# A change to a kernel

A Trainium2 kernel in raw Bass. Each change is traced through the code before it is run; then its result is given, and at the end why.

## The inputs

From the reference program:

~~~python
D_MODEL = 1024
BATCH = 1
SEQ = 256
DEPTH = 1
HEAD_DIM = 64
SB_HEADS = 8
MB_HEADS = 8
SB_WIDTH = SB_HEADS * HEAD_DIM
MB_WIDTH = MB_HEADS * HEAD_DIM
SB_QBLOCK = 128
MB_BLOCK = 256
MB_TOPK = 3
MB_QCHUNK = 64
REL_BUCKETS = 32
REL_MAX_DIST = 128
IN_WIDTH = 3 * SB_WIDTH + 3 * MB_WIDTH + 2 * D_MODEL
N_EXPERTS = 64
N_GROUPS = 8
TOPK_GROUPS = 4
TOPK_EXPERTS = 8
EXPERT_FF = 256
SHARED_FF = 256
ROUTED_SCALE = 2.5
MOE_ROW_BLOCK = 256
N_MOD = 6
EPS = 1e-6
NEG = -1e30
D_CONV = D_MODEL
CONV_WIDTH = 3
MLA_HEADS = 8
QK_NOPE = 128
QK_ROPE = 64
V_HEAD = 128
Q_LORA = 256
KV_LORA = 128
ROPE_THETA = 10000.0
Q_BLOCK = 128
MEM_LEN = 256
MEM_HEADS = 4
MEM_HEAD_DIM = D_MODEL // MEM_HEADS
N_EXPERTS_2 = 16
EXPERT_FF_2 = 1024
CAPACITY_FACTOR = 2
IN_COLS = 3 * D_CONV + Q_LORA + KV_LORA + QK_ROPE + 2 * D_MODEL
_drawn_inputs = setup_inputs
def setup_inputs(seed=0):
    out = dict(first_inputs(seed))
    for name, value in second_inputs(seed + 1).items():
        if name != "x":
            out[name + "_2"] = value
    return out
def setup_inputs(seed=0):
    import zlib
    import numpy as np
    out = dict(_drawn_inputs(seed))
    spreads = {}
    factors = {'norm_mix_g_2': 2.917,
     'conv_b_2': 4.249,
     'q_norm_g_2': 8.0,
     'kv_norm_g_2': 8.0,
     'b_gate_2': 8.0,
     'norm_mem_g_2': 8.0,
     'norm_memkv_g_2': 8.0,
     'norm_moe_g_2': 10.209,
     'norm_final_g_2': 8.031}
    for name, (base, spread) in spreads.items():
        noise = np.random.default_rng([zlib.crc32(name.encode()), seed]).standard_normal(out[name].shape)
        drawn = base * np.exp(spread * noise) if base else spread * noise
        out[name] = __import__('jax').numpy.asarray(drawn.astype(out[name].dtype))
    for name, factor in factors.items():
        out[name] = (out[name] * factor).astype(out[name].dtype)
    return out
~~~

## The kernel

This version passes the check below. Parts that the changes do not touch are left out, as marked.

~~~python
import math
from contextlib import ExitStack
import numpy as np
import concourse.bass as bass
from concourse import mybir
F32 = mybir.dt.float32
I32 = mybir.dt.int32
ALU = mybir.AluOpType
ACT = mybir.ActivationFunctionType
AX = mybir.AxisListType.X
P = 128
D = 1024
KT = D // P
T = 256
TT = T // P
EPS = 1e-6
NEG = -1e30
HEADS = 8
HD = 64
E1, FF1, SLOTS1 = 64, 256, 64
GROUPS, TOPK = 8, 8
PAIRS_PER_TURN = 2
TURNS1 = E1 // (2 * PAIRS_PER_TURN)
EXTRA = T * TOPK // SLOTS1
ITEMS = E1 + EXTRA + 4
FAR = 1.0e6
E2, FF2, CAP2 = 16, 1024, 32
TURNS2 = E2 // 4
MLA_NOPE, MLA_ROPE, MLA_V = 128, 64, 128
QL, KVL = 256, 128
MEMH = 4
RING, SLOT = 6, 4096
BANKS = 7
PAD = 383
VEC = {}
# ... lines 36 to 43 left out
C_WIDTH = 770
R_COS, R_SIN, R_PERM, R_WIDTH = 0, 256, 512, 640
# ... lines 46 to 49 left out
    before = (r[:, None] < r[None, :]).astype(np.float32)
# ... lines 51 to 57 left out
    half = MLA_ROPE // 2
# ... lines 59 to 74 left out
ADA_FIRST, ADA = 4, 12
IN_A = {}
CHUNKS_A = [("w_ada", 512 * _j, 512, 8) for _j in range(ADA_FIRST)] + [("w_mem_kv_2", 512 * _j, 512, 8) for _j in range(4)]
# ... lines 78 to 83 left out
CHUNKS_B = [("w_in_2", 3072, 448, 8), ("w_in_2", 0, 512, 8), ("w_in_2", 512, 512, 8), ("w_uq_2", 0, 1536, 2), ("w_ukv_2", 0, 2048, 1)]
# ... lines 85 to 87 left out
NA, NB = len(CHUNKS_A), len(CHUNKS_B)
JOBS = ["vec"] + [f"memT{j}" for j in range(4)] + [f"xT{j}" for j in range(4)] + ["ms0", "ms1"]
# ... lines 90 to 124 left out
AT = {name: (n % BANKS, n // BANKS) for n, name in enumerate(JOBS)}
# ... lines 126 to 128 left out
def last_uses(names):
    return list({AT[n][0]: n for n in names}.values())
def build(nc, a, out):
    ctx = ExitStack()
    with ctx:
        def sb(name, shape, dt=F32):
            return ctx.enter_context(nc.sbuf_tensor(name, shape, dt))
        def sem(name):
            return ctx.enter_context(nc.semaphore(name))
        ring = sb("ring", [P, RING, SLOT])
        NBUF, BUF = 13, KT * T
        arena = sb("arena", [P, NBUF * BUF])
        cst = sb("constants", [P, C_WIDTH])
        vec = sb("vectors", [P, 256])
        mod = sb("mod", [P, 48])
        items = sb("items", [P, 2, TT, ITEMS])
        small = sb("small", [P, 192])
        rbias = sb("router_bias_rows", [P, E1])
        tab_i = sb("item_table", [1, 64], I32)
        psum = ctx.enter_context(nc.psum_tensor("psum", [P, 8, 512], F32))
        bias_dram = nc.dram_tensor("bias_rows", (HEADS, P, PAD), F32, kind="Internal").ap()
        def buf(i, n=BUF, off=0):
            return arena[:, i * BUF + off:i * BUF + off + n]
        def tiles(i, n=KT):
            return buf(i, n * T).rearrange("p (k t) -> p k t", t=T)
        ident = cst[:, C_ID:C_ID + P]
        before = cst[:, C_BEFORE:C_BEFORE + P]
        after = cst[:, C_AFTER:C_AFTER + P]
        ones = cst[:, C_ONES:C_ONES + P]
        mask3 = cst[:, C_BEFORE:C_BEFORE + 3 * P]
        iota = cst[:, C_IOTA:C_IOTA + P]
        xT, hT = tiles(0), tiles(1)
        QK = tiles(2, 16)
        V1 = buf(4).rearrange("p (t f) -> p t f", t=TT)
        G1 = tiles(5, 16)
        OT = tiles(7)
# ... lines 165 to 187 left out
        def rstd_of(n):
            return buf(8, T, (n % 2) * T)
        gs = small[:, 8:24]
        wr1 = buf(10, KT * E1).rearrange("p (k e) -> p k e", k=KT)
        hN = buf(2).rearrange("p (t f) -> p t f", t=TT)
        xg = [buf(3, KT * P, i * KT * P).rearrange("p (k c) -> p k c", k=KT) for i in range(2)]
        shg_s, sha = tiles(4, 2), buf(4, 512, 512).rearrange("p (k t) -> p k t", t=T)
        rt = buf(7)
        Pg = buf(5, TT * P, 0).rearrange("p (t c) -> p t c", t=TT)
        Pw = buf(5, TT * P, 256).rearrange("p (t c) -> p t c", t=TT)
        PwT = [buf(5, T, 512 + i * T) for i in range(2)]
        gu_s = buf(5, 512, 1024)
        sil_s = buf(5, 256, 1536)
        aT1 = buf(5, 256, 1792)
        y_s = buf(6, D, 0)
        gates = tiles(2, 16)
        xcT, gbT = tiles(4), tiles(5)
# ... lines 205 to 223 left out
        def vcol(name, k):
            table, off = (VEC, 0) if name in VEC else (VEC2, P)
            return vec[:, off + table[name][0] + k:off + table[name][0] + k + 1]
        def vcols(name):
            table, off = (VEC, 0) if name in VEC else (VEC2, P)
            return vec[:, off + table[name][0]:off + table[name][0] + table[name][1]]
# ... lines 230 to 235 left out
        used_a, used_b = sem("chunks_used_a"), sem("chunks_used_b")
# ... lines 237 to 248 left out
        act_func = sem("act_value_ready")
        sh_ready, route_ready = sem("shared_hidden_ready"), sem("routing_step_ready")
        table_ready = sem("item_table_ready")
        p_ready, gathered, g_copied = sem("onehot_ready"), sem("gathered"), sem("gather_copied")
        gu_copied, turned, sil_ready, aT_ready = sem("gu_copied"), sem("gu_transposed"), sem("silu_ready"), sem("hidden_ready")
        y_done, y0_copied, y1_copied, pwT_done, pwT_copied, scattered = (
            sem(n) for n in ("y_done", "y0_copied", "y1_copied", "weights_transposed", "weights_copied", "scattered"))
        acc_ready, acc_read = sem("accumulators_ready"), sem("accumulators_read")
        q_scaled, rope_done, conv_ready = sem("low_rank_normed"), sem("rotated"), sem("convolved")
        p2_ready, gathered2, g2_copied, pwT2_done, pwT2_copied, gu2_copied, turned2, sil2_ready, aT2_ready, y20_copied, y21_copied, scattered2 = (
# ... lines 259 to 261 left out
        def bank(name):
            return psum[:, AT[name][0], :]
        def full(eng, name):
            eng.wait_ge(bank_full[AT[name][0]], AT[name][1] + 1)
            return bank(name)
        def evacuated(eng, name):
            eng.wait_ge(bank_free[AT[name][0]], AT[name][1] + 1)
        def frees(ins, name):
            ins.then_inc(bank_free[AT[name][0]], 1)
        def slot_a(n):
            return ring[:, n % RING, :]
        def slot_b(n):
            return ring[:, (NA + n) % RING, :]
        CA = {c: n for n, c in enumerate(CHUNKS_A)}
        CB = {c: n for n, c in enumerate(CHUNKS_B)}
        @block.sync
        def _(sp):
            def load(ap, spec, done):
                name, c0, cols, k = spec
                if name == "shared_gu":
                    half = ap.rearrange("p (g k f) -> p g k f", g=2, k=KT)
                    sp.dma_start(half[:, 0], a["w_gate_sh"][0].rearrange("(k p) f -> p k f", p=P)).then_inc(done, 16)
                    sp.dma_start(half[:, 1], a["w_up_sh"][0].rearrange("(k p) f -> p k f", p=P)).then_inc(done, 16)
                else:
                    sp.dma_start(ap[:, 0:k * cols].rearrange("p (k c) -> p k c", k=k),
                                 a[name][0, :, c0:c0 + cols].rearrange("(k p) c -> p k c", p=P)).then_inc(done, 16)
# ... lines 288 to 345 left out
        PIECES_A = [2 if c[0] == "shared_gu" else 1 for c in CHUNKS_A]
        TURN1_SUM = [2, 2, 2, 2, 2, 2]
        def arrived_a(eng, n):
            eng.wait_ge(load_a[n % RING], 16 * sum(PIECES_A[m] for m in range(n % RING, n + 1, RING)))
        def arrived_moe1(eng, i, c):
            s = (NA + c) % RING
            base = sum(PIECES_A[m] for m in range(s, NA, RING))
            eng.wait_ge(load_a[s], i * 32 + 16 * (base + 2))
        def arrived_b(eng, n):
            s = (NA + n) % RING
            eng.wait_ge(load_b[s], 16 * (n // RING + 1))
        def arrived_moe2(eng, i, c):
            s = (NA + NB + c) % RING
            base = len([m for m in range(NB) if (NA + m) % RING == s])
            pieces = [2] * 16 + [4] * 8
            mine = [m for m in range(24) if (NA + NB + m) % RING == s]
            eng.wait_ge(load_b[s], i * (16 * sum(pieces[m] for m in mine)) + 16 * (base + sum(pieces[m] for m in mine if m <= c)))
# ... lines 363 to 380 left out
        def _(act):
            A = nc.scalar.activation
            def copy_out(name, dst, src=None):
                src = full(act, name) if src is None else src
                frees(A(dst, src, ACT.Copy), name)
# ... lines 386 to 404 left out
            def rms_act(n):
                act.wait_ge(mean_ready, n + 1)
                A(rstd_of(n), rstd_of(n), ACT.Ln).then_inc(act_step, 1)
                act.wait_ge(act_step, n + 1)
                A(rstd_of(n), rstd_of(n), ACT.Exp, scale=-0.5).then_inc(rstd_ready, 1)
            rms_act(0)
            rms_act(1)
            def ada_copy(n):
                if n >= 2:
                    act.wait_ge(mod_full, n - 1)
                copy_out(f"ada{n}", ada_rows[n % 2])
# ... lines 416 to 471 left out
            for q in range(4):
                A(G1[:, 4 * q:4 * q + 4, :], G1[:, 4 * q:4 * q + 4, :], ACT.Exp, scale=-1.0).then_inc(gates_exp, 1)
            rms_act(2)
            for k in range(KT):
# ... lines 476 to 478 left out
            act.wait_ge(route_ready, 1)
            A(rt[:, 0:P], rt[:, 0:P], ACT.Exp, scale=-1.0).then_inc(act_func, 1)
            for j in range(4):
                nm = f"hN{j}"
                if j == 0:
                    evacuated(act, "out3")
                t, half = j // 2, j % 2
                dst = hN[:, t, :].rearrange("p (k c) -> p c k", k=KT)[:, 64 * half:64 * half + 64, :]
                frees(A(dst, full(act, nm).rearrange("p (c k) -> p c k", k=KT), ACT.Copy), nm)
            frees(A(shg_s, full(act, "shg").rearrange("p (k t) -> p k t", t=T), ACT.Silu), "shg")
            act.wait_ge(table_ready, 1)
            extra = act.value_load(tab_i[0:1, 32:33], min_val=0, max_val=EXTRA // 4)
            turns1 = act.snap(extra + TURNS1)
            with act.Fori(0, turns1) as i:
                for j in range(PAIRS_PER_TURN):
                    act.wait_ge(used_a, i * 6 + (NA + 3 * j + 2))
                    A(gu_s, psum[:, 5, :], ACT.Copy).then_inc(gu_copied, 1)
                    act.wait_ge(turned, i * 2 + (j + 1))
                    act.wait_ge(aT_ready, i * 2 + (j + 1))
                    A(sil_s, psum[:, 6, 0:256], ACT.Silu).then_inc(sil_ready, 1)
                    act.wait_ge(y_done, i * 4 + (2 * j + 1))
                    act.wait_ge(scattered, i * 2 + (j + 1))
                    A(y_s[:, 0:512], psum[:, 7, :], ACT.Copy).then_inc(y0_copied, 1)
            rms_act(3)
            rms_act(4)
            for nm, dst in (("cq", low[:, 0:2, :]), ("ckv", low[:, 2:4, :])):
# ... lines 505 to 509 left out
            act.wait_ge(act_func, 10)
            A(rstd_lo, rstd_lo, ACT.Exp, scale=-0.5).then_inc(act_func, 1)
            for j in range(2, 4):
                copy_out(f"xc{j}", xcT[:, 2 * j:2 * j + 2, :], full(act, f"xc{j}").rearrange("p (k t) -> p k t", t=T))
# ... lines 514 to 533 left out
                def fill(n):
                    nm = f"fill{n}"
                    if n < 4:
                        copy_out(nm, gbT[:, 2 * n:2 * n + 2, :], full(act, nm).rearrange("p (k t) -> p k t", t=T))
                    elif n >= 8:
                        ps = full(act, nm)
                        for t in range(2):
                            m = 2 * (n - 8) + t
                            ins = A(gates[:, m, :], ps[:, t * T:(t + 1) * T], ACT.Exp, scale=-1.0,
                                    bias=small[:, 32 + m:33 + m])
                        frees(ins, nm)
# ... lines 545 to 590 left out
        def _(dve):
            V = nc.vector
            steps = [0]
            def step(ins):
                ins.then_inc(dve_step, 1)
                steps[0] += 1
                return steps[0]
            def after_step(n=None):
                dve.wait_ge(dve_step, steps[0] if n is None else n)
# ... lines 600 to 614 left out
            def squares(n, src, sqb):
                V.tensor_tensor(sqb[:, 0:4, :], src[:, 0:4, :], src[:, 0:4, :], ALU.mult).then_inc(squares_ready, 1)
                V.tensor_tensor(sqb[:, 4:8, :], src[:, 4:8, :], src[:, 4:8, :], ALU.mult).then_inc(squares_ready, 1)
            def mean(n):
                name = f"ms{n}"
                ps = full(dve, name)
                frees(V.tensor_scalar(rstd_of(n), ps[:, 0:T], 1.0 / D, EPS, ALU.mult, ALU.add), name)
                evacuated(dve, name)
                dve.sem_inc(mean_ready, 1)
            def scaled(n, dst, src, gain):
                dve.wait_ge(rstd_ready, n + 1)
                for k in range(KT):
                    ins = V.scalar_tensor_tensor(dst[:, k, :], src[:, k, :], gain(k), rstd_of(n), ALU.mult, ALU.mult)
                return ins
# ... lines 629 to 637 left out
            NF = 4 * ADA_FIRST
# ... lines 639 to 708 left out
            for j in range(4):
# ... lines 710 to 715 left out
                V.tensor_tensor(merged[:, 2 * j:2 * j + 2, :], merged[:, 2 * j:2 * j + 2, :], G1[:, 8 + 2 * j:10 + 2 * j, :],
                                ALU.add).then_inc(merged_ready, 1)
            def residual(name, m0, gate):
                ps = full(dve, name)
                for t in range(2):
                    ins = V.scalar_tensor_tensor(xT[:, m0 + t, :], ps[:, t * T:(t + 1) * T], gate(m0 + t), xT[:, m0 + t, :],
                                                 ALU.mult, ALU.add)
                frees(ins, name)
# ... lines 724 to 727 left out
            squares(2, xT, sq[1])
            mean(2)
            scaled(2, hT, xT, lambda k: gs[:, 8 + k:9 + k]).then_inc(normed, 1)
            lg = rt[:, 0:P]
            sc = rt[:, P:2 * P]
            ch = rt[:, 2 * P:3 * P]
            gsc = rt[:, 3 * P:3 * P + 16]
# ... lines 735 to 786 left out
            after_step()
            V.tensor_scalar(sel, rep, -3e38, None, ALU.is_equal).then_inc(route_ready, 1)
            dve.wait_ge(route_ready, 2)
            for t in range(TT):
# ... lines 791 to 797 left out
            for t in range(TT):
                e = slice(t * E1, (t + 1) * E1)
                step(V.tensor_scalar(wts[:, e], wts[:, e], den[:, 2 + t:3 + t], 2.5, ALU.mult, ALU.mult))
            ps = full(dve, "rank1")
            frees(V.scalar_tensor_tensor(rk, ps[:, 0:P], FAR, sel, ALU.add, ALU.mult), "rank1")
            evacuated(dve, "rank1")
            after_step()
# ... lines 805 to 866 left out
            turns1 = dve.snap(extra + TURNS1)
            def onehots(col0):
                for t in range(TT):
                    for j in range(2):
                        r = items[:, 0, t, bass.ds(col0 + j, 1)]
                        w = items[:, 1, t, bass.ds(col0 + j, 1)]
                        c = slice(SLOTS1 * j, SLOTS1 * (j + 1))
                        V.tensor_scalar(Pg[:, t, c], iota[:, 0:SLOTS1], r, None, ALU.is_equal)
                        ins = V.tensor_scalar(Pw[:, t, c], iota[:, 0:SLOTS1], r, w, ALU.is_equal, ALU.mult)
                return ins
            def gather_copy(q, par, half, lead):
                dve.wait_ge(gathered, q)
                V.tensor_copy(xg[par][:, 4 * half:4 * half + 4, :], psum[:, 4, :].rearrange("p (k c) -> p k c", k=4))\
                 .then_inc(g_copied, 1)
            dve.sem_inc(aT_ready, 1)
            onehots(0).then_inc(p_ready, 1)
            gather_copy(1, 0, 0, 0)
            gather_copy(2, 0, 1, 0)
            dve.wait_ge(pwT_done, 1)
            V.tensor_copy(PwT[0], psum[:, 6, 0:T]).then_inc(pwT_copied, 1)
            onehots(2).then_inc(p_ready, 1)
            with dve.Fori(0, turns1) as i:
                for j in range(PAIRS_PER_TURN):
                    nxt = (j + 1) % 2
                    gather_copy(i * 4 + (2 * j + 3), nxt, 0, 0)
                    gather_copy(i * 4 + (2 * j + 4), nxt, 1, 0)
                    dve.wait_ge(sil_ready, i * 2 + (j + 1))
                    V.tensor_tensor(aT1, sil_s, psum[:, 6, 256:512], ALU.mult).then_inc(aT_ready, 1)
                    dve.wait_ge(pwT_done, i * 2 + (j + 2))
                    V.tensor_copy(PwT[nxt], psum[:, 6, 0:T]).then_inc(pwT_copied, 1)
                    dve.wait_ge(y_done, i * 4 + (2 * j + 2))
                    dve.wait_ge(scattered, i * 2 + (j + 1))
                    V.tensor_copy(y_s[:, 512:D], psum[:, 5, :]).then_inc(y1_copied, 1)
                    onehots(i * 4 + (2 * j + 4)).then_inc(p_ready, 1)
            dve.wait_ge(scattered, turns1 * 2 + 1)
            def add_accumulated(gate):
                for m in range(KT):
                    ps = psum[:, m // 2, (m % 2) * T:(m % 2) * T + T]
                    if gate is None:
                        ins = V.tensor_tensor(xT[:, m, :], ps, xT[:, m, :], ALU.add)
                    else:
                        ins = V.scalar_tensor_tensor(xT[:, m, :], ps, gate(m), xT[:, m, :], ALU.mult, ALU.add)
                ins.then_inc(acc_read, 1)
# ... lines 910 to 949 left out
            def softmax_max(name, h, scale):
                ps = full(dve, name)
                step(V.tensor_reduce(mx2[:, h % 2, :], ps.rearrange("p (t k) -> p t k", t=TT), AX, ALU.max, negate=True))
                after_step()
                V.tensor_scalar(mx2[:, h % 2, :], mx2[:, h % 2, :], scale, None, ALU.mult).then_inc(at_max, 1)
            def softmax_norm(name, h):
                evacuated(dve, name)
                step(V.reciprocal(sm2[:, h % 2, :], sm2[:, h % 2, :]))
                after_step()
                p = at_p[h % 2]
                V.tensor_scalar(p[:, 0:T], p[:, 0:T], sm2[:, h % 2, 0:1], None, ALU.mult)
                V.tensor_scalar(p[:, T:2 * T], p[:, T:2 * T], sm2[:, h % 2, 1:2], None, ALU.mult).then_inc(at_p_ready, 1)
            def conv_tile(k):
                y, v = low[:, k % 2, :], xcT[:, k, :]
                step(V.tensor_scalar(y, v, vcol("conv_w_2", 8 + k), vcol("conv_b_2", k), ALU.mult, ALU.add))
                after_step()
                step(V.scalar_tensor_tensor(y[:, 1:T], v[:, 0:T - 1], vcol("conv_w_2", k), y[:, 1:T], ALU.mult, ALU.add))
                after_step()
                step(V.scalar_tensor_tensor(y[:, 0:T - 1], v[:, 1:T], vcol("conv_w_2", 16 + k), y[:, 0:T - 1], ALU.mult, ALU.add))
                after_step()
                V.tensor_tensor(gbT[:, k, :], y, gbT[:, k, :], ALU.mult).then_inc(conv_ready, 1)
# ... lines 971 to 1000 left out
            def plain_residual(name, m0):
                ps = full(dve, name).rearrange("p (k t) -> p k t", t=T)
                frees(V.tensor_tensor(xT[:, m0:m0 + 2, :], ps, xT[:, m0:m0 + 2, :], ALU.add), name)
# ... lines 1004 to 1055 left out
            with dve.Fori(0, TURNS2) as i:
# ... lines 1057 to 1064 left out
                ins.then_inc(p2_ready, 1)
                for half in range(2):
                    dve.wait_ge(gathered2, i * 2 + (half + 1))
                    V.tensor_copy(xg[0][:, 4 * half:4 * half + 4, :], psum[:, 4, :].rearrange("p (k c) -> p k c", k=4))\
                     .then_inc(g2_copied, 1)
                dve.wait_ge(pwT2_done, i + 2)
                V.tensor_copy(PwT[0], psum[:, 6, 0:T]).then_inc(pwT2_copied, 1)
                for e in range(4):
                    dve.wait_ge(sil2_ready, i * 4 + (e + 1))
                    V.tensor_tensor(aT2[e].rearrange("p (h f) c -> p f h c", h=2),
# ... lines 1075 to 1077 left out
                dve.wait_ge(used_b, i * 24 + (NB + 24))
                dve.wait_ge(scattered2, i + 1)
                V.tensor_copy(y_s[:, 512:D], psum[:, 7, :]).then_inc(y21_copied, 1)
            dve.wait_ge(scattered2, TURNS2 + 1)
            add_accumulated(None)
            dve.wait_ge(acc_read, 2)
# ... lines 1084 to 1091 left out
        def _(pe):
# ... lines 1093 to 1095 left out
            def start(name):
                opened.append(name)
                b, use = AT[name]
                if use:
                    pe.wait_ge(bank_free[b], use)
                return bank(name)
            def done(ins, name):
                ins.then_inc(bank_full[AT[name][0]], 1)
            def project(name, w, src, m, uses=None):
                ps = start(name)
                nk = w.shape[1]
                for t in range(2):
                    for k in range(nk):
                        ins = mm(ps[:, t * T:(t + 1) * T], w[:, k, (m + t) * P:(m + t + 1) * P], src[:, k, :],
                                 start=(k == 0), stop=(k == nk - 1))
                done(ins, name)
            def project_rows(name, w, src, t, cols=512):
                ps = start(name)
                nk = w.shape[1]
                for k in range(nk):
                    ins = mm(ps[:, 0:cols], src[:, k, t * P:(t + 1) * P], w[:, k, 0:cols], start=(k == 0), stop=(k == nk - 1))
                done(ins, name)
            def mean_square(n, sqb):
                ps = start(f"ms{n}")
                base = 2 * n + (n > 4)
                for k in range(KT):
                    if k % 4 == 0:
                        pe.wait_ge(squares_ready, base + k // 4 + 1)
                    ins = mm(ps[:, 0:T], ones, sqb[:, k, :], start=(k == 0), stop=(k == KT - 1))
                done(ins, f"ms{n}")
            def chunk_a(n, cols):
                arrived_a(pe, n)
                k = CHUNKS_A[n][3]
                return slot_a(n)[:, 0:k * cols].rearrange("p (k c) -> p k c", k=k)
            def chunk_b(n, cols):
                arrived_b(pe, n)
                k = CHUNKS_B[n][3]
                return slot_b(n)[:, 0:k * cols].rearrange("p (k c) -> p k c", k=k)
            def used(sem_):
                pe.sem_inc(sem_, 1)
# ... lines 1136 to 1154 left out
            def columns(n):
                evacuated(pe, f"ada{n}")
                for b in range(4):
                    m = 4 * n + b
                    ins = mm(psum[:, 7, m:m + 1], ada_rows[n % 2][:, b * P:(b + 1) * P], sel_col, start=True, stop=True)
                ins.then_inc(mod_full, 1)
# ... lines 1161 to 1279 left out
            def rows_of_h(prefix):
                for j in range(4):
                    ps = start(f"{prefix}{j}")
                    t, half = j // 2, j % 2
                    for k in range(4):
                        ins = turn(ps[:, k * P:(k + 1) * P], hT[:, 4 * half + k, t * P:(t + 1) * P], ident)
                    done(ins, f"{prefix}{j}")
# ... lines 1287 to 1313 left out
            OH, CH = rt[0:64, 1440:1472], rt[0:64, 1472:1504]
# ... lines 1315 to 1337 left out
            pe.wait_ge(table_ready, 1)
            extra = pe.value_load(tab_i[0:1, 32:33], min_val=0, max_val=EXTRA // 4)
            turns1 = pe.snap(extra + TURNS1)
            def gather(half, done_sem):
                for k in range(4):
                    for t in range(TT):
                        kk = 4 * half + k
                        ins = mm(psum[:, 4, k * P:(k + 1) * P], hN[:, t, kk * P:(kk + 1) * P], Pg[:, t, :],
                                 start=(t == 0), stop=(t == TT - 1))
                ins.then_inc(done_sem, 1)
            def weights_turn(done_sem):
                for t in range(TT):
                    ins = turn(psum[:, 6, t * P:(t + 1) * P], Pw[:, t, :], ident)
                ins.then_inc(done_sem, 1)
            def scatter(m0, wT):
                for m in range(m0, m0 + 4):
                    ins = mm(acc(m), y_s[:, m * P:(m + 1) * P], wT, start=False, stop=False, skip_group_check=True)
                return ins
            pe.sem_inc(scattered, 1)
            pe.wait_ge(p_ready, 1)
            gather(0, gathered)
            pe.wait_ge(g_copied, 1)
            gather(1, gathered)
            weights_turn(pwT_done)
            with pe.Fori(0, turns1) as i:
                for j in range(PAIRS_PER_TURN):
                    c = 3 * j
                    arrived_moe1(pe, i, c)
                    arrived_moe1(pe, i, c + 1)
                    pe.wait_ge(g_copied, i * 4 + (2 * j + 2))
                    ws = [ring[:, (NA + c + e) % RING, :].rearrange("p (g k f) -> p g k f", g=2, k=KT) for e in range(2)]
                    for k in range(KT):
                        for e in range(2):
                            ins = mm(psum[64 * e:64 * e + 64, 5, :], xg[j][:, k, 64 * e:64 * e + 64], ws[e][:, :, k, :],
                                     start=(k == 0), stop=(k == KT - 1))
                    ins.then_inc(used_a, 2)
                    pe.wait_ge(p_ready, i * 2 + (j + 2))
                    gather(0, gathered)
                    pe.wait_ge(gu_copied, i * 2 + (j + 1))
                    pe.wait_ge(pwT_copied, i * 2 + (j + 1))
                    for b in range(4):
                        src = gu_s[:, 256 * (b // 2) + b % 2:256 * (b // 2) + 256:2]
                        ins = turn(psum[:, 6, b * P:(b + 1) * P], src, ident)
                    ins.then_inc(turned, 1)
                    pe.wait_ge(g_copied, i * 4 + (2 * j + 3))
                    gather(1, gathered)
                    pe.wait_ge(aT_ready, i * 2 + (j + 2))
                    arrived_moe1(pe, i, c + 2)
                    wd = ring[:, (NA + c + 2) % RING, :].rearrange("p (e k f) -> p e k f", e=2, k=2)
                    for half in range(2):
                        b = 7 if half == 0 else 5
                        for k in range(2):
                            for e in range(2):
                                ins = mm(psum[64 * e:64 * e + 64, b, :], aT1[:, k * P + 64 * e:k * P + 64 * e + 64],
                                         wd[:, e, k, half * 512:(half + 1) * 512], start=(k == 0), stop=(k == 1))
                        ins.then_inc(y_done, 1)
                    for t in range(TT):
                        ins = turn(psum[:, 6, t * P:(t + 1) * P], Pw[:, t, :], ident)
                    ins.then_inc(pwT_done, 1)
                    pe.wait_ge(y_done, i * 4 + (2 * j + 2))
                    pe.sem_inc(used_a, 1)
                    pe.wait_ge(y0_copied, i * 2 + (j + 1))
                    scatter(0, PwT[j])
                    pe.wait_ge(y1_copied, i * 2 + (j + 1))
                    scatter(4, PwT[j]).then_inc(scattered, 1)
            pe.wait_ge(acc_read, 1)
            mean_square(3, sq[1])
            mean_square(4, sq[1])
# ... lines 1406 to 1431 left out
            HQ = MLA_NOPE + MLA_ROPE
# ... lines 1433 to 1451 left out
            HK = MLA_NOPE + MLA_V
# ... lines 1453 to 1479 left out
            def fill(n):
                nonlocal w_f
                if n % 2 == 0:
                    w_f = chunk_b(5 + n // 2, 512)
                project(f"fill{n}", w_f, hT2, 2 * (n % 2))
                if n % 2:
                    full(pe, f"fill{n}")
                    used(used_b)
# ... lines 1488 to 1605 left out
            for nm in ("gN0", "gN1", "gN2", "gN3"):
                evacuated(pe, nm)
            pe.wait_ge(route_ready, 9)
            pe.sem_inc(pwT2_done, 1)
            pe.sem_inc(scattered2, 1)
            for m in range(0, KT, 2):
                mm(psum[:, m // 2, :], zeros, cst[:, 0:512], start=True, stop=False, skip_group_check=True)
            with pe.Fori(0, TURNS2) as i:
# ... lines 1614 to 1620 left out
                for e in range(4):
# ... lines 1622 to 1626 left out
                    for c in range(4 * e, 4 * e + 4):
                        arrived_moe2(pe, i, c)
                        w = ring[:, (NA + NB + c) % RING, :].rearrange("p (g k f) -> p g k f", g=2, k=2)
                        for k in range(2):
                            for q in range(4):
                                kk = 2 * (c % 4) + k
                                ins = mm(psum[32 * q:32 * q + 32, b, :], xg[0][:, kk, CAP2 * e:CAP2 * (e + 1)],
                                         w[:, q // 2, k, (q % 2) * 512:(q % 2 + 1) * 512], start=(kk == 0), stop=(kk == KT - 1))
                        ins.then_inc(used_b, 1)
                    pe.wait_ge(gu2_copied, i * 4 + (e + 1))
                    if e == 0:
                        pe.wait_ge(pwT2_copied, i + 1)
                    else:
                        pe.wait_ge(aT2_ready, i * 4 + (e + 1))
# ... lines 1641 to 1651 left out
                                     w[:, e, half * 512:(half + 1) * 512], start=(k == 0), stop=(k == KT - 1))
                    ins.then_inc(used_b, 1)
                pe.wait_ge(y20_copied, i + 2)
                scatter(0, PwT[0])
                pe.wait_ge(y21_copied, i + 2)
                scatter(4, PwT[0]).then_inc(scattered2, 1)
            pe.wait_ge(acc_read, 2)
            mean_square(7, sq[1])
            pe.wait_ge(normed, 8)
# ... lines 1661 to 1667 left out
_OUTS = [((1, T, D), "float32")]
def kernel(**inputs):
# ... lines 1670 to 1675 left out
    for name, value in {**inputs, **shape_tables()}.items():
        x = _np.ascontiguousarray(value)
        arrays[f"in_{name}_dram"] = x
        aps[name] = nc.dram_tensor(f"in_{name}_dram", x.shape, _mybir.dt.from_np(x.dtype), kind="ExternalInput").ap()
    out = nc.dram_tensor("out_0_dram", _OUTS[0][0], _mybir.dt.from_np(_np.dtype(_OUTS[0][1])), kind="ExternalOutput").ap()
# ... lines 1681 to 1684 left out
~~~

## The check

Each version is built for the chip and then run in the instruction-level simulator with its race detector on. The run must end, and the outputs must be finite and agree with the reference within bounds. A version can fail by a data race, a semaphore race, a deadlock, NaN or inf, wrong values, a read of memory that it has not written, or a refusal by the build. The simulator fills memory that was never written with NaN and refuses most reads of bytes that still belong to an earlier tile. The race detector takes semaphore waits and drains, with what follows from them, as order. Queue order serves between TensorE's matmuls and transposes, except in the row-tile case below; on another engine it does not order a compute instruction's write after an earlier compute instruction's read, whatever the distance. It also counts as data races, when nothing orders them, two engines on one PSUM bank and 32-partition quadrant, reads included; two matmuls from different row tiles of one tiling mode into one bank and quadrant; and two Pool instructions in which different Q7 cores both read or both write the same 16 partitions, the cores being counted from each operand's start partition. A wait on an engine's compute instruction covers its earlier compute instructions. Most reads of SBUF or PSUM bytes last written under another tensor's name are refused, padding included.

## Change 1, to the kernel above

~~~diff
--- before.py
+++ after.py
@@ -4,6 +4,7 @@
 import concourse.bass as bass
 from concourse import mybir
 F32 = mybir.dt.float32
+F32R = mybir.dt.float32r
 I32 = mybir.dt.int32
 ALU = mybir.AluOpType
 ACT = mybir.ActivationFunctionType
@@ -137,7 +138,10 @@
             return ctx.enter_context(nc.semaphore(name))
         ring = sb("ring", [P, RING, SLOT])
         NBUF, BUF = 13, KT * T
-        arena = sb("arena", [P, NBUF * BUF])
+        sb("arena_place", [P, NBUF * BUF])
+        place = nc.sbuf_base - NBUF * BUF * 4
+        arena = nc.alloc_sbuf_tensor_at("arena", [P, NBUF * BUF], F32, offset=place)
+        arena_r = nc.alloc_sbuf_tensor_at("arena_r", [P, NBUF * BUF], F32R, offset=place)
         cst = sb("constants", [P, C_WIDTH])
         vec = sb("vectors", [P, 256])
         mod = sb("mod", [P, 48])
@@ -149,6 +153,8 @@
         bias_dram = nc.dram_tensor("bias_rows", (HEADS, P, PAD), F32, kind="Internal").ap()
         def buf(i, n=BUF, off=0):
             return arena[:, i * BUF + off:i * BUF + off + n]
+        def buf_r(i, n=BUF, off=0):
+            return arena_r[:, i * BUF + off:i * BUF + off + n]
         def tiles(i, n=KT):
             return buf(i, n * T).rearrange("p (k t) -> p k t", t=T)
         ident = cst[:, C_ID:C_ID + P]
@@ -190,15 +196,24 @@
         gs = small[:, 8:24]
         wr1 = buf(10, KT * E1).rearrange("p (k e) -> p k e", k=KT)
         hN = buf(2).rearrange("p (t f) -> p t f", t=TT)
-        xg = [buf(3, KT * P, i * KT * P).rearrange("p (k c) -> p k c", k=KT) for i in range(2)]
+        hN_hi, hN_lo = (buf_r(i).rearrange("p (t f) -> p t f", t=TT) for i in (2, 3))
+        hN_hi32 = buf_r(2).bitcast(F32).rearrange("p (t f) -> p t f", t=TT)
+        xg1 = buf(8).rearrange("p (k c) -> p k c", k=KT)
+        Pg1 = buf_r(5, 2 * T, 0).rearrange("p (t c) -> p t c", t=TT)
+        Pg1_32 = buf_r(5, 2 * T, 0).bitcast(F32).rearrange("p (t c) -> p t c", t=TT)
+        Pw1 = buf(5, 2 * T, 2 * T).rearrange("p (t c) -> p t c", t=TT)
+        PT1 = [buf_r(5, T, (4 + i) * T) for i in range(2)]
+        y_hi, y_lo = buf_r(6, D, 0), buf_r(6, D, D)
+        y_hi32 = y_hi.bitcast(F32)
+        sil1, aT1 = buf(10, 256, 1024), buf(10, 256, 1280)
+        wslot = small[:, 48:50]
+        xg = buf(3, KT * P).rearrange("p (k c) -> p k c", k=KT)
         shg_s, sha = tiles(4, 2), buf(4, 512, 512).rearrange("p (k t) -> p k t", t=T)
         rt = buf(7)
         Pg = buf(5, TT * P, 0).rearrange("p (t c) -> p t c", t=TT)
         Pw = buf(5, TT * P, 256).rearrange("p (t c) -> p t c", t=TT)
-        PwT = [buf(5, T, 512 + i * T) for i in range(2)]
-        gu_s = buf(5, 512, 1024)
-        sil_s = buf(5, 256, 1536)
-        aT1 = buf(5, 256, 1792)
+        PwT = buf(5, T, 512)
+        gu_s = buf(5, 512, 1536)
         y_s = buf(6, D, 0)
         gates = tiles(2, 16)
         xcT, gbT = tiles(4), tiles(5)
@@ -249,10 +264,11 @@
         act_func = sem("act_value_ready")
         sh_ready, route_ready = sem("shared_hidden_ready"), sem("routing_step_ready")
         table_ready = sem("item_table_ready")
+        hn_high = sem("h_rows_high_ready")
+        y_high0, y_high1, y_copied = sem("y0_high_ready"), sem("y1_high_ready"), sem("y_split")
         p_ready, gathered, g_copied = sem("onehot_ready"), sem("gathered"), sem("gather_copied")
         gu_copied, turned, sil_ready, aT_ready = sem("gu_copied"), sem("gu_transposed"), sem("silu_ready"), sem("hidden_ready")
-        y_done, y0_copied, y1_copied, pwT_done, pwT_copied, scattered = (
-            sem(n) for n in ("y_done", "y0_copied", "y1_copied", "weights_transposed", "weights_copied", "scattered"))
+        y0_done, pT_done, pT_copied, scattered = (sem(n) for n in ("y0_done", "onehot_transposed", "onehot_copied", "scattered"))
         acc_ready, acc_read = sem("accumulators_ready"), sem("accumulators_read")
         q_scaled, rope_done, conv_ready = sem("low_rank_normed"), sem("rotated"), sem("convolved")
         p2_ready, gathered2, g2_copied, pwT2_done, pwT2_copied, gu2_copied, turned2, sil2_ready, aT2_ready, y20_copied, y21_copied, scattered2 = (
@@ -483,8 +499,8 @@
                 if j == 0:
                     evacuated(act, "out3")
                 t, half = j // 2, j % 2
-                dst = hN[:, t, :].rearrange("p (k c) -> p c k", k=KT)[:, 64 * half:64 * half + 64, :]
-                frees(A(dst, full(act, nm).rearrange("p (c k) -> p c k", k=KT), ACT.Copy), nm)
+                dst = hN_hi[:, t, :].rearrange("p (k c) -> p c k", k=KT)[:, 64 * half:64 * half + 64, :]
+                A(dst, full(act, nm).rearrange("p (c k) -> p c k", k=KT), ACT.Copy).then_inc(hn_high, 1)
             frees(A(shg_s, full(act, "shg").rearrange("p (k t) -> p k t", t=T), ACT.Silu), "shg")
             act.wait_ge(table_ready, 1)
             extra = act.value_load(tab_i[0:1, 32:33], min_val=0, max_val=EXTRA // 4)
@@ -495,10 +511,12 @@
                     A(gu_s, psum[:, 5, :], ACT.Copy).then_inc(gu_copied, 1)
                     act.wait_ge(turned, i * 2 + (j + 1))
                     act.wait_ge(aT_ready, i * 2 + (j + 1))
-                    A(sil_s, psum[:, 6, 0:256], ACT.Silu).then_inc(sil_ready, 1)
-                    act.wait_ge(y_done, i * 4 + (2 * j + 1))
-                    act.wait_ge(scattered, i * 2 + (j + 1))
-                    A(y_s[:, 0:512], psum[:, 7, :], ACT.Copy).then_inc(y0_copied, 1)
+                    A(sil1, psum[:, 6, 0:256], ACT.Silu).then_inc(sil_ready, 1)
+                    act.wait_ge(pT_copied, i * 2 + (j + 1))
+                    act.wait_ge(y0_done, i * 2 + (j + 1))
+                    A(y_hi[:, 0:512], psum[:, 4, :], ACT.Copy, scale=wslot[:, j:j + 1]).then_inc(y_high0, 1)
+                    act.wait_ge(used_a, i * 6 + (NA + 3 * j + 3))
+                    A(y_hi[:, 512:D], psum[:, 7, :], ACT.Copy, scale=wslot[:, j:j + 1]).then_inc(y_high1, 1)
             rms_act(3)
             rms_act(4)
             for nm, dst in (("cq", low[:, 0:2, :]), ("ckv", low[:, 2:4, :])):
@@ -728,6 +746,12 @@
             squares(2, xT, sq[1])
             mean(2)
             scaled(2, hT, xT, lambda k: gs[:, 8 + k:9 + k]).then_inc(normed, 1)
+            def rows_low(j):
+                t, half = j // 2, j % 2
+                v = lambda ap: ap[:, t, :].rearrange("p (k c) -> p c k", k=KT)[:, 64 * half:64 * half + 64, :]
+                ps = full(dve, f"hN{j}")
+                dve.wait_ge(hn_high, j + 1)
+                frees(V.tensor_tensor(v(hN_lo), ps.rearrange("p (c k) -> p c k", k=KT), v(hN_hi32), ALU.subtract), f"hN{j}")
             lg = rt[:, 0:P]
             sc = rt[:, P:2 * P]
             ch = rt[:, 2 * P:3 * P]
@@ -798,6 +822,8 @@
             for t in range(TT):
                 e = slice(t * E1, (t + 1) * E1)
                 step(V.tensor_scalar(wts[:, e], wts[:, e], den[:, 2 + t:3 + t], 2.5, ALU.mult, ALU.mult))
+            for j in range(4):
+                rows_low(j)
             ps = full(dve, "rank1")
             frees(V.scalar_tensor_tensor(rk, ps[:, 0:P], FAR, sel, ALU.add, ALU.mult), "rank1")
             evacuated(dve, "rank1")
@@ -867,37 +893,46 @@
             turns1 = dve.snap(extra + TURNS1)
             def onehots(col0):
                 for t in range(TT):
-                    for j in range(2):
+                    for j in range(4):
                         r = items[:, 0, t, bass.ds(col0 + j, 1)]
                         w = items[:, 1, t, bass.ds(col0 + j, 1)]
                         c = slice(SLOTS1 * j, SLOTS1 * (j + 1))
-                        V.tensor_scalar(Pg[:, t, c], iota[:, 0:SLOTS1], r, None, ALU.is_equal)
-                        ins = V.tensor_scalar(Pw[:, t, c], iota[:, 0:SLOTS1], r, w, ALU.is_equal, ALU.mult)
-                return ins
-            def gather_copy(q, par, half, lead):
-                dve.wait_ge(gathered, q)
-                V.tensor_copy(xg[par][:, 4 * half:4 * half + 4, :], psum[:, 4, :].rearrange("p (k c) -> p k c", k=4))\
-                 .then_inc(g_copied, 1)
+                        V.tensor_scalar(Pg1[:, t, c], iota[:, 0:SLOTS1], r, None, ALU.is_equal)
+                        ins = V.tensor_scalar(Pw1[:, t, c], iota[:, 0:SLOTS1], r, w, ALU.is_equal, ALU.mult)
+                ins.then_inc(p_ready, 1)
+            def gather_copy(quarter, count):
+                dve.wait_ge(gathered, count)
+                V.tensor_copy(xg1[:, 2 * quarter:2 * quarter + 2, :],
+                              psum[:, 4 + 3 * (quarter % 2), :].rearrange("p (k c) -> p k c", k=2)).then_inc(g_copied, 1)
+            def transposed_copy(pair, count):
+                dve.wait_ge(pT_done, count)
+                V.tensor_copy(wslot[:, pair:pair + 1], psum[:, 6, T:T + 1])
+                V.tensor_copy(PT1[pair], psum[:, 6, 0:T]).then_inc(pT_copied, 1)
+            V.memset(buf_r(6).bitcast(F32), 0.0)
             dve.sem_inc(aT_ready, 1)
-            onehots(0).then_inc(p_ready, 1)
-            gather_copy(1, 0, 0, 0)
-            gather_copy(2, 0, 1, 0)
-            dve.wait_ge(pwT_done, 1)
-            V.tensor_copy(PwT[0], psum[:, 6, 0:T]).then_inc(pwT_copied, 1)
-            onehots(2).then_inc(p_ready, 1)
+            onehots(0)
+            V.memset(PT1[1].bitcast(F32), 0.0).then_inc(y_copied, 1)
+            for q in range(4):
+                gather_copy(q, q + 1)
+            transposed_copy(0, 1)
             with dve.Fori(0, turns1) as i:
                 for j in range(PAIRS_PER_TURN):
-                    nxt = (j + 1) % 2
-                    gather_copy(i * 4 + (2 * j + 3), nxt, 0, 0)
-                    gather_copy(i * 4 + (2 * j + 4), nxt, 1, 0)
+                    if j == 1:
+                        gather_copy(0, i * 4 + 5)
+                        gather_copy(1, i * 4 + 6)
                     dve.wait_ge(sil_ready, i * 2 + (j + 1))
-                    V.tensor_tensor(aT1, sil_s, psum[:, 6, 256:512], ALU.mult).then_inc(aT_ready, 1)
-                    dve.wait_ge(pwT_done, i * 2 + (j + 2))
-                    V.tensor_copy(PwT[nxt], psum[:, 6, 0:T]).then_inc(pwT_copied, 1)
-                    dve.wait_ge(y_done, i * 4 + (2 * j + 2))
-                    dve.wait_ge(scattered, i * 2 + (j + 1))
-                    V.tensor_copy(y_s[:, 512:D], psum[:, 5, :]).then_inc(y1_copied, 1)
-                    onehots(i * 4 + (2 * j + 4)).then_inc(p_ready, 1)
+                    V.tensor_tensor(aT1, sil1, psum[:, 6, 256:512], ALU.mult).then_inc(aT_ready, 1)
+                    if j == 1:
+                        gather_copy(2, i * 4 + 7)
+                        gather_copy(3, i * 4 + 8)
+                    dve.wait_ge(y_high0, i * 2 + (j + 1))
+                    V.scalar_tensor_tensor(y_lo[:, 0:512], psum[:, 4, :], wslot[:, j:j + 1], y_hi32[:, 0:512], ALU.mult, ALU.subtract)
+                    transposed_copy((j + 1) % 2, i * 2 + (j + 2))
+                    dve.wait_ge(y_high1, i * 2 + (j + 1))
+                    V.scalar_tensor_tensor(y_lo[:, 512:D], psum[:, 7, :], wslot[:, j:j + 1], y_hi32[:, 512:D], ALU.mult, ALU.subtract)\
+                     .then_inc(y_copied, 1)
+                    if j == 0:
+                        onehots(i * 4 + 4)
             dve.wait_ge(scattered, turns1 * 2 + 1)
             def add_accumulated(gate):
                 for m in range(KT):
@@ -1065,10 +1100,10 @@
                 ins.then_inc(p2_ready, 1)
                 for half in range(2):
                     dve.wait_ge(gathered2, i * 2 + (half + 1))
-                    V.tensor_copy(xg[0][:, 4 * half:4 * half + 4, :], psum[:, 4, :].rearrange("p (k c) -> p k c", k=4))\
+                    V.tensor_copy(xg[:, 4 * half:4 * half + 4, :], psum[:, 4, :].rearrange("p (k c) -> p k c", k=4))\
                      .then_inc(g2_copied, 1)
                 dve.wait_ge(pwT2_done, i + 2)
-                V.tensor_copy(PwT[0], psum[:, 6, 0:T]).then_inc(pwT2_copied, 1)
+                V.tensor_copy(PwT, psum[:, 6, 0:T]).then_inc(pwT2_copied, 1)
                 for e in range(4):
                     dve.wait_ge(sil2_ready, i * 4 + (e + 1))
                     V.tensor_tensor(aT2[e].rearrange("p (h f) c -> p f h c", h=2),
@@ -1338,68 +1373,80 @@
             pe.wait_ge(table_ready, 1)
             extra = pe.value_load(tab_i[0:1, 32:33], min_val=0, max_val=EXTRA // 4)
             turns1 = pe.snap(extra + TURNS1)
-            def gather(half, done_sem):
-                for k in range(4):
+            def scatter1(pair, m0, m1):
+                for m in range(m0, m1):
+                    for y in (y_hi, y_lo):
+                        ins = mm(acc(m), y[:, m * P:(m + 1) * P], PT1[pair], start=False, stop=False, skip_group_check=True)
+                return ins
+            def gather1(quarter):
+                for k in range(2):
                     for t in range(TT):
-                        kk = 4 * half + k
-                        ins = mm(psum[:, 4, k * P:(k + 1) * P], hN[:, t, kk * P:(kk + 1) * P], Pg[:, t, :],
-                                 start=(t == 0), stop=(t == TT - 1))
-                ins.then_inc(done_sem, 1)
-            def weights_turn(done_sem):
+                        for h in (hN_hi, hN_lo):
+                            kk = 2 * quarter + k
+                            ins = mm(psum[:, 4 + 3 * (quarter % 2), k * T:(k + 1) * T], h[:, t, kk * P:(kk + 1) * P], Pg1[:, t, :],
+                                     start=(t == 0 and h is hN_hi), stop=(t == TT - 1 and h is hN_lo))
+                ins.then_inc(gathered, 1)
+            def onehot_turn(pair):
                 for t in range(TT):
-                    ins = turn(psum[:, 6, t * P:(t + 1) * P], Pw[:, t, :], ident)
-                ins.then_inc(done_sem, 1)
-            def scatter(m0, wT):
-                for m in range(m0, m0 + 4):
-                    ins = mm(acc(m), y_s[:, m * P:(m + 1) * P], wT, start=False, stop=False, skip_group_check=True)
-                return ins
-            pe.sem_inc(scattered, 1)
+                    turn(psum[:, 6, t * P:(t + 1) * P], Pg1_32[:, t, pair * P:(pair + 1) * P], ident)
+                for t in range(TT):
+                    ins = mm(psum[:, 6, T:T + 1], Pw1[:, t, pair * P:(pair + 1) * P], ones[:, 0:1], start=(t == 0), stop=(t == TT - 1))
+                ins.then_inc(pT_done, 1)
             pe.wait_ge(p_ready, 1)
-            gather(0, gathered)
-            pe.wait_ge(g_copied, 1)
-            gather(1, gathered)
-            weights_turn(pwT_done)
+            gather1(0)
+            gather1(1)
+            for q in (2, 3):
+                pe.wait_ge(g_copied, q - 1)
+                gather1(q)
+            onehot_turn(0)
             with pe.Fori(0, turns1) as i:
                 for j in range(PAIRS_PER_TURN):
                     c = 3 * j
                     arrived_moe1(pe, i, c)
                     arrived_moe1(pe, i, c + 1)
-                    pe.wait_ge(g_copied, i * 4 + (2 * j + 2))
+                    pe.wait_ge(g_copied, i * 4 + 4)
                     ws = [ring[:, (NA + c + e) % RING, :].rearrange("p (g k f) -> p g k f", g=2, k=KT) for e in range(2)]
                     for k in range(KT):
                         for e in range(2):
-                            ins = mm(psum[64 * e:64 * e + 64, 5, :], xg[j][:, k, 64 * e:64 * e + 64], ws[e][:, :, k, :],
+                            ins = mm(psum[64 * e:64 * e + 64, 5, :], xg1[:, k, P * j + 64 * e:P * j + 64 * e + 64], ws[e][:, :, k, :],
                                      start=(k == 0), stop=(k == KT - 1))
                     ins.then_inc(used_a, 2)
-                    pe.wait_ge(p_ready, i * 2 + (j + 2))
-                    gather(0, gathered)
+                    pe.wait_ge(y_copied, i * 2 + (j + 1))
+                    if j == 0:
+                        scatter1(1, 0, 4)
+                    else:
+                        pe.wait_ge(p_ready, i + 2)
+                        gather1(0)
                     pe.wait_ge(gu_copied, i * 2 + (j + 1))
-                    pe.wait_ge(pwT_copied, i * 2 + (j + 1))
+                    pe.wait_ge(pT_copied, i * 2 + (j + 1))
                     for b in range(4):
                         src = gu_s[:, 256 * (b // 2) + b % 2:256 * (b // 2) + 256:2]
                         ins = turn(psum[:, 6, b * P:(b + 1) * P], src, ident)
                     ins.then_inc(turned, 1)
-                    pe.wait_ge(g_copied, i * 4 + (2 * j + 3))
-                    gather(1, gathered)
+                    if j == 0:
+                        scatter1(1, 4, 8).then_inc(scattered, 1)
+                    else:
+                        gather1(1)
+                        pe.wait_ge(g_copied, i * 4 + 5)
+                        gather1(2)
+                        scatter1(0, 0, 8).then_inc(scattered, 1)
+                        pe.wait_ge(g_copied, i * 4 + 6)
+                        gather1(3)
                     pe.wait_ge(aT_ready, i * 2 + (j + 2))
                     arrived_moe1(pe, i, c + 2)
                     wd = ring[:, (NA + c + 2) % RING, :].rearrange("p (e k f) -> p e k f", e=2, k=2)
                     for half in range(2):
-                        b = 7 if half == 0 else 5
+                        if j == 1:
+                            pe.wait_ge(g_copied, i * 4 + (7 + half))
+                        b = 4 + 3 * half
                         for k in range(2):
                             for e in range(2):
                                 ins = mm(psum[64 * e:64 * e + 64, b, :], aT1[:, k * P + 64 * e:k * P + 64 * e + 64],
                                          wd[:, e, k, half * 512:(half + 1) * 512], start=(k == 0), stop=(k == 1))
-                        ins.then_inc(y_done, 1)
-                    for t in range(TT):
-                        ins = turn(psum[:, 6, t * P:(t + 1) * P], Pw[:, t, :], ident)
-                    ins.then_inc(pwT_done, 1)
-                    pe.wait_ge(y_done, i * 4 + (2 * j + 2))
-                    pe.sem_inc(used_a, 1)
-                    pe.wait_ge(y0_copied, i * 2 + (j + 1))
-                    scatter(0, PwT[j])
-                    pe.wait_ge(y1_copied, i * 2 + (j + 1))
-                    scatter(4, PwT[j]).then_inc(scattered, 1)
+                        ins.then_inc(used_a if half else y0_done, 1)
+                    onehot_turn((j + 1) % 2)
+            pe.wait_ge(y_copied, turns1 * 2 + 1)
+            scatter1(1, 0, 8).then_inc(scattered, 1)
             pe.wait_ge(acc_read, 1)
             mean_square(3, sq[1])
             mean_square(4, sq[1])
@@ -1606,6 +1653,21 @@
             for nm in ("gN0", "gN1", "gN2", "gN3"):
                 evacuated(pe, nm)
             pe.wait_ge(route_ready, 9)
+            def gather(half, done_sem):
+                for k in range(4):
+                    for t in range(TT):
+                        kk = 4 * half + k
+                        ins = mm(psum[:, 4, k * P:(k + 1) * P], hN[:, t, kk * P:(kk + 1) * P], Pg[:, t, :],
+                                 start=(t == 0), stop=(t == TT - 1))
+                ins.then_inc(done_sem, 1)
+            def weights_turn(done_sem):
+                for t in range(TT):
+                    ins = turn(psum[:, 6, t * P:(t + 1) * P], Pw[:, t, :], ident)
+                ins.then_inc(done_sem, 1)
+            def scatter(m0, wT):
+                for m in range(m0, m0 + 4):
+                    ins = mm(acc(m), y_s[:, m * P:(m + 1) * P], wT, start=False, stop=False, skip_group_check=True)
+                return ins
             pe.sem_inc(pwT2_done, 1)
             pe.sem_inc(scattered2, 1)
             for m in range(0, KT, 2):
@@ -1630,7 +1692,7 @@
                         for k in range(2):
                             for q in range(4):
                                 kk = 2 * (c % 4) + k
-                                ins = mm(psum[32 * q:32 * q + 32, b, :], xg[0][:, kk, CAP2 * e:CAP2 * (e + 1)],
+                                ins = mm(psum[32 * q:32 * q + 32, b, :], xg[:, kk, CAP2 * e:CAP2 * (e + 1)],
                                          w[:, q // 2, k, (q % 2) * 512:(q % 2 + 1) * 512], start=(kk == 0), stop=(kk == KT - 1))
                         ins.then_inc(used_b, 1)
                     pe.wait_ge(gu2_copied, i * 4 + (e + 1))
@@ -1652,9 +1714,9 @@
                                      w[:, e, half * 512:(half + 1) * 512], start=(k == 0), stop=(k == KT - 1))
                     ins.then_inc(used_b, 1)
                 pe.wait_ge(y20_copied, i + 2)
-                scatter(0, PwT[0])
+                scatter(0, PwT)
                 pe.wait_ge(y21_copied, i + 2)
-                scatter(4, PwT[0]).then_inc(scattered2, 1)
+                scatter(4, PwT).then_inc(scattered2, 1)
             pe.wait_ge(acc_read, 2)
             mean_square(7, sq[1])
             pe.wait_ge(normed, 8)
~~~

### Trace

1. Hunks in order.
   - F32R is added.
   - The arena becomes a placeholder plus two tensors at one offset, `arena` (F32) and `arena_r` (F32R).
   - `buf_r` is added.
   - New views: `hN_hi`/`hN_lo` (2, 3), `xg1` (8), `Pg1`/`Pw1`/`PT1`/`gu_s` (5), `y_hi`/`y_lo` (6), `sil1`/`aT1` (10), `wslot` (small 48:50).
   - Semaphores are renamed or added.
   - ACT: the hN copies lose `frees` and gain `hn_high`; the loop body writes scaled y.
   - DVE: `rows_low`, four-column onehots, quarter gather copies, `transposed_copy`.
   - PE: a new loop over banks 4 to 7, with the scatter one pair late.
   - Second mixture: `xg[0]` and `PwT[0]` become `xg` and `PwT`; its helpers move down.

2. Space. Ring 98304 + arena 106496 + constants 3080 + vectors 1024 + mod 192 + items 1600 + small 768 + router rows 256 + table 256 = 211976 bytes, against about 212,800 usable. The aliases are placed over the placeholder, so nothing is added, provided `nc.sbuf_base` is then the arena's end; 106496 needs no padding.

3. Are bytes read under a name that did not write them last? `hN_hi` is written by ACT under `arena_r` and read by DVE as `hN_hi32` and by PE, both `arena_r`. `hN_lo`, `Pg1`, `PT1` and y are likewise. The first reads of y and `PT1[1]` are covered by `V.memset(buf_r(6).bitcast(F32), 0.0)` and the `PT1[1]` memset. `Pw1`, `gu_s`, `xg1`, `sil1` and `aT1` are `arena` throughout. In buffer 5 the ranges are 0-512, 512-1024, 1024-1536 and 1536-2048, disjoint. The later `Pg`, `Pw`, `PwT`, `xg`, `y_s` are written through `arena` before use in the printed lines.

4. hN handover. Can ACT and DVE meet on one bank? `rows_low` waits `hn_high` j+1, so ACT has read bank hNj first; DVE then frees it. PE gets both halves through `p_ready`, since DVE itself waited on ACT. Could the late free deadlock? It now sits before `rank1` on DVE; the PE job order (1287-1337) is not printed. With seven banks, four hN, shg and rank1 need not share one, and no printed line closes a cycle.

5. Prologue. `gather1(0)` takes bank 4, `gather1(1)` bank 7, quarters 2 and 3 wait `g_copied` 1 and 2. DVE copies at `gathered` 1..4. `onehot_turn(0)` fills bank 6, columns 0:256 plus column 256. `transposed_copy(0, 1)` writes `wslot` then `PT1[0]`. Counts: `g_copied` 4, `pT_done` 1, `pT_copied` 1, `y_copied` 1, `p_ready` 1, `aT_ready` 1.

6. Trip i=0, j=0. PE waits `g_copied` 4, writes bank 5, adds 2 to `used_a`. `y_copied` 1 admits `scatter1(1, 0, 4)` on zeros. After `gu_copied` 1 and `pT_copied` 1 it overwrites bank 6. ACT reads columns 0:256, and DVE reads 256:512 only after `sil_ready`. `aT_ready` 2 admits y into banks 4 and 7, whose gather copies ended with `g_copied` 4. `onehot_turn(1)` rewrites bank 6 after both readers finished.

7. Are ACT and DVE apart on y? ACT reads bank 4 after `y0_done` 1; DVE reads it after `y_high0` 1. Bank 7 is the same, through `used_a` NA+3 and `y_high1`. ACT overwrites `y_hi` only after `y0_done`, which follows the zero scatter on PE; matmuls complete in program order by the Trainium skill's TensorE page. So those reads are finished.

8. Trip i=0, j=1. `y_copied` 2 means both readers of banks 4 and 7 are finished; `p_ready` 2 comes from `onehots(4)` at the end of j=0. `gather1(0)` uses bank 4. DVE overwrites `xg1` after `gathered` 5, which follows this pair's gate/up matmuls. `gather1(1)` uses bank 7; quarter 2 waits `g_copied` 5, quarter 3 waits 6. y waits 7 for bank 4 and 8 for bank 7. DVE's order is copies 5 and 6, aT, copies 7 and 8. PE needs copy 6 before quarter 3 and aT before y, so no cycle.

9. Is anything overwritten early? `onehots(4)` replaces `Pg1` and `Pw1` after `pT_done` 2, so pair 1's transposition has read them. `PT1[1]` is replaced at j=0 after `pT_done` 2, behind `scatter1(1, 4, 8)`; `PT1[0]` at j=1 after `pT_done` 3, behind `scatter1(0, 0, 8)`. `wslot[0]` is replaced at j=1 after DVE waited `y_high1` 1 in j=0; DVE's own earlier read is covered by `y_copied`, PE's wait on it, then `pT_done`. A same-engine read of fresh `wslot` would need a wait: `y_high0` follows ACT's `pT_copied` wait, which closes it.

10. Remaining reuse. `gu_s`: ACT waits the next pair's `used_a`, behind the transposes. `sil1`: ACT waits `aT_ready`. `aT1`: DVE waits `sil_ready`, which follows `turned`, behind the previous y matmuls. The whole of buffer 8 is now taken, where rstd used 512 columns; DVE's earlier rstd reads precede `p_ready`, which PE waited for.

11. Middle and last trips. At i=5: `g_copied` 24, `p_ready` 7, `y_copied` 11 and 12, all matching four, one and two per trip. At i=23 `onehots(96)` reads columns 96 to 99, and `ITEMS` is 100; the earlier loop also reached 99. After the loop `y_copied` 49 admits the last scatter with `PT1[1]`; `scattered` totals 2*24+1 = 49, DVE's wait. The removed initial `scattered` increment is replaced by this one.

12. Values. The weight per slot is `Pw1` summed against ones, column by slot, and it scales y on ACT and DVE. The scatter uses a 0/1 `PT1`, equal to scattering by weight. Hi plus lo restores fp32 around float32r, if the write rounds; the Trainium skill does not say. The float32r operands are paired on both sides of each matmul. The memsets through `bitcast(F32)` feed float32r matmuls; zero is exact, but a builder rule on producers cannot be excluded.

13. Weighing. No printed wait is missing and no count disagrees. The riskiest access is `gather1(0)` into bank 4 at j=1 just after ACT and DVE read y there, closed by `pe.wait_ge(y_copied, i * 2 + (j + 1))`. What remains is the unseen job order, unseen users of buffers 8 and 10, and the builder's view of float32r. The forecast is a pass.

Verdict before the run: it passes the check (chance of passing: 73 in 100).

### Result

The version passed the check.

## Why change 1 passed

A near version read memory that it had not written, or went out of bounds:

~~~text
RuntimeError: Attempt to read data for sbuf tensor arena_49 (id: 8) accessed memory that's potentially conflicting with
  - arena_r_50 (line 144, 
~~~

From that version to this one:

~~~diff
--- before.py
+++ after.py
@@ -198,12 +198,12 @@
         hN = buf(2).rearrange("p (t f) -> p t f", t=TT)
         hN_hi, hN_lo = (buf_r(i).rearrange("p (t f) -> p t f", t=TT) for i in (2, 3))
-        hN_hi32 = buf(2).rearrange("p (t f) -> p t f", t=TT)
+        hN_hi32 = buf_r(2).bitcast(F32).rearrange("p (t f) -> p t f", t=TT)
         xg1 = buf(8).rearrange("p (k c) -> p k c", k=KT)
         Pg1 = buf_r(5, 2 * T, 0).rearrange("p (t c) -> p t c", t=TT)
-        Pg1_32 = buf(5, 2 * T, 0).rearrange("p (t c) -> p t c", t=TT)
+        Pg1_32 = buf_r(5, 2 * T, 0).bitcast(F32).rearrange("p (t c) -> p t c", t=TT)
         Pw1 = buf(5, 2 * T, 2 * T).rearrange("p (t c) -> p t c", t=TT)
         PT1 = [buf_r(5, T, (4 + i) * T) for i in range(2)]
         y_hi, y_lo = buf_r(6, D, 0), buf_r(6, D, D)
-        y_hi32 = buf(6, D, 0)
+        y_hi32 = y_hi.bitcast(F32)
         sil1, aT1 = buf(10, 256, 1024), buf(10, 256, 1280)
         wslot = small[:, 48:50]
@@ -909,11 +909,8 @@
                 V.tensor_copy(wslot[:, pair:pair + 1], psum[:, 6, T:T + 1])
                 V.tensor_copy(PT1[pair], psum[:, 6, 0:T]).then_inc(pT_copied, 1)
-            V.memset(buf(6), 0.0)
-            V.memset(buf(5, T, 5 * T), 0.0)
+            V.memset(buf_r(6).bitcast(F32), 0.0)
             dve.sem_inc(aT_ready, 1)
             onehots(0)
-            step(V.tensor_copy(y_hi, y_hi32))
-            V.tensor_copy(y_lo, buf(6, D, D))
-            V.tensor_copy(PT1[1], buf(5, T, 5 * T)).then_inc(y_copied, 1)
+            V.memset(PT1[1].bitcast(F32), 0.0).then_inc(y_copied, 1)
             for q in range(4):
                 gather_copy(q, q + 1)
~~~

The deciding rule comes from the check and matches the message: most reads of bytes last written under another tensor's name are refused. `arena` and `arena_r` are two tensors at the same `offset=place`, so the easiest thing to break was an F32 view of bytes that were written as float32r.

The version holds because those views stay in `arena_r` and change only the dtype: `hN_hi32 = buf_r(2).bitcast(F32)`, `Pg1_32 = buf_r(5, 2 * T, 0).bitcast(F32)` and `y_hi32 = y_hi.bitcast(F32)`.

The near version built `hN_hi32`, `Pg1_32` and `y_hi32` with `buf(...)`, which names `arena`, while ACT wrote `hN_hi` and `y_hi`, and DVE wrote `Pg1`, through `arena_r`. Its message is a read for `arena_49` against `arena_r_50`, which is that mismatch. It does not name the instruction. The likely pair is ACT's copy into `hN_hi` and the `ALU.subtract` read of `v(hN_hi32)` in `rows_low`, the first such read in the printed order. `y_hi32` in the loop would have met the same rule later (not run).

The bytes and addresses are the same under either name, so this is the checker's ownership rule. Neither version was run on a chip.

The trace in hindsight. The forecast was right. Step 3 decided it: it asked which name last wrote each aliased range and found `hN_hi32`, `Pg1`, `PT1` and y all in `arena_r`. Step 13 ranked a PSUM reuse in bank 4 as riskiest, although the fault of the near version lay in the names of step 3. One sentence of the trace says too much: step 3 ends that the later `Pg`, `Pw`, `PwT`, `xg` and `y_s` are written through `arena` in the printed lines, but those lines show this only for `xg`, `PwT` and the second half of `y_s`; the writes of `Pg`, `Pw` and the first half of `y_s` are left out. Step 4's job order and step 10's other users of buffers 8 and 10 rested on left-out lines. Step 2's reading of `nc.sbuf_base` and step 12's rounding of float32r writes were assumptions. The pass settles in the simulator the doubts on job order, on placement and on the builder's acceptance of the zero memsets through `bitcast(F32)`.

To carry over. When a change lays two tensors of different dtype over the same SBUF bytes, check for every read that its view comes from the tensor that last wrote those bytes; take a second dtype by `bitcast` of that tensor, not from the other one.
